# A change to a kernel

A Trainium2 kernel in raw Bass. Each change is traced through the code before it is run; then its result is given, and at the end why.

## The inputs

From the reference program:

~~~python
D_MODEL = 2048
BATCH = 1
SEQ = 512
DEPTH = 1
N_MIXERS = 4
D_FF = 4 * D_MODEL
EPS = 1e-6
NEG = -1e30
FORCE = 1e30
CONV_WIDTH = 31
NSA_HEADS = 16
NSA_HEAD_DIM = D_MODEL // NSA_HEADS
NSA_KV_GROUPS = 4
NSA_HPG = NSA_HEADS // NSA_KV_GROUPS
CMP_BLOCK = 32
CMP_STRIDE = 16
SEL_BLOCK = 64
SEL_TOPK = 16
WINDOW = 512
NSA_Q_CHUNK = 32
POOL_WINDOWS = (2, 4, 8, 16)
POOL_GROUPS = len(POOL_WINDOWS)
POOL_GROUP_DIM = D_MODEL // POOL_GROUPS
MLA_HEADS = 16
MLA_NOPE_DIM = 128
MLA_ROPE_DIM = 64
MLA_V_DIM = 128
MLA_Q_RANK = 512
MLA_KV_RANK = 256
ROPE_THETA = 10000.0
MLA_Q_CHUNK = 128
N_USES = tuple((DEPTH - m + N_MIXERS - 1) // N_MIXERS for m in range(N_MIXERS))
kernel_name = "hybrid_conv_nsa_pool_mla_trunk"
~~~

The reference program's inputs, by name, type and shape:

~~~text
x: float32 [1, 512, 2048]
c: float32 [1, 2048]
ada_w: float32 [1, 2048, 12288]
ada_b: float32 [1, 12288]
norm1_g: float32 [1, 2048]
norm2_g: float32 [1, 2048]
mlp_w1: float32 [1, 2048, 8192]
mlp_w2: float32 [1, 8192, 2048]
final_g: float32 [2048]
conv_w_in: float32 [1, 2048, 4096]
conv_b_in: float32 [1, 4096]
conv_w_dw: float32 [1, 31, 2048]
conv_b_dw: float32 [1, 2048]
conv_ln_g: float32 [1, 2048]
conv_ln_b: float32 [1, 2048]
conv_w_out: float32 [1, 2048, 2048]
conv_b_out: float32 [1, 2048]
nsa_w_q: float32 [0, 2048, 2048]
nsa_w_kv_cmp: float32 [0, 2048, 1024]
nsa_w_kv_slc: float32 [0, 2048, 1024]
nsa_w_kv_win: float32 [0, 2048, 1024]
nsa_cmp_pe: float32 [0, 2, 32, 128]
nsa_cmp_w1: float32 [0, 2, 32, 128, 128]
nsa_cmp_w2: float32 [0, 2, 128, 128]
nsa_w_gate: float32 [0, 2048, 48]
nsa_b_gate: float32 [0, 48]
nsa_w_o: float32 [0, 2048, 2048]
pool_w: float32 [0, 4, 512, 512]
pool_b: float32 [0, 2048]
pool_scale: float32 [0, 2048]
mla_w_dq: float32 [0, 2048, 512]
mla_q_norm_g: float32 [0, 512]
mla_w_uq: float32 [0, 512, 3072]
mla_w_dkv: float32 [0, 2048, 320]
mla_kv_norm_g: float32 [0, 256]
mla_w_uk: float32 [0, 256, 2048]
mla_w_uv: float32 [0, 256, 2048]
mla_w_o: float32 [0, 2048, 2048]
~~~

## The kernel

This version passes the check below. Parts that the changes do not touch are left out, as marked.

~~~python
from contextlib import ExitStack
import numpy as np
import concourse.bass as bass
from concourse import mybir
F32 = mybir.dt.float32
F32R = mybir.dt.float32r
ALU = mybir.AluOpType
ACT = mybir.ActivationFunctionType
ET = mybir.EngineType
P = 128
D = 2048
T = 512
KC = D // P
FF = 4 * D
BLK = 8
NBLK = FF // P // BLK
TAPS = 31
EPS = 1e-6
TILES = 16
U = TILES * P
RAW = 4
# ... lines 22 to 31 stand in the diff
COL, _n = {}, 0
for _name, _w in PARAMS:
    COL[_name] = _n
    _n += _w
NPAR = _n
def trunk_kernel(nc, xT, c, w, ada, par, out):
    x_d = xT.rearrange("(k p) t -> p k t", p=P)
    out_d = out.rearrange("(k p) t -> p k t", p=P)
    with ExitStack() as ctx:
        def sb(name, shape, dt=F32, scope=ctx):
            return scope.enter_context(nc.sbuf_tensor(name, shape, dt))
        def sem(name):
            return ctx.enter_context(nc.semaphore(name))
        xb = sb("xb", [P, KC * T])
        hhi = sb("hhi", [P, KC * T], F32R)
        hlo = sb("hlo", [P, KC * T], F32R)
        raw = sb("raw", [P, RAW, U])
        whi = sb("whi", [P, WS, U], F32R)
        wlo = sb("wlo", [P, WS, U], F32R)
        pr = sb("pr", [P, NPAR])
        mod = sb("mod", [P, ADA])
        modb = sb("modb", [P, ADA])
        b1p = sb("b1p", [P, 2 * KC])
        g1b = sb("g1b", [P, KC])
        rstd = sb("rstd", [P, T])
        ta = sb("ta", [P, T])
# ... lines 58 to 75 stand in the diff
            return buf[:, bass.ds(k * T + lo, n)]
        def col(name, k, n=1):
            return pr[:, bass.ds(COL[name] + k, n)]
        x_in = [sem(f"x_in{i}") for i in range(4)]
        xr_in = [sem(f"xr_in{i}") for i in range(4)]
        c_in, par_in = sem("c_in"), sem("par_in")
# ... lines 82 to 88 stand in the diff
        unit_done = sem("unit_done")
        ada_mul = sem("ada_mul")
        ada_used = sem("ada_used")
        small = sem("small")
        xsq_done = sem("xsq_done")
# ... lines 94 to 100 stand in the diff
        hhi_done = sem("hhi_done")
        hlo_done = sem("hlo_done")
        sig_done = sem("sig_done")
        glu_done = sem("glu_done")
        conv_done = sem("conv_done")
        csq_done = sem("csq_done")
        s1_done = sem("s1_done")
        s2_done = sem("s2_done")
        yg_done = sem("yg_done")
        x1_done = sem("x1_done")
        x1sq_done = sem("x1sq_done")
        ss1_done = sem("ss1_done")
        relu_done = sem("relu_done")
        dsq_done = sem("dsq_done")
        dhi_done = sem("dhi_done")
        dlo_done = sem("dlo_done")
# ... lines 117 to 126 stand in the diff
            eng.wait_ge(ada_in[a % 2], 16 * (a // 2 + 1) + 8 * off)
        @block.sync
        def _(sp):
            sp.dma_start(csb[:], c.partition_broadcast(P)).then_inc(c_in, 16)
            sp.dma_start(pr[:], par).then_inc(par_in, 16)
            for i in range(4):
                sp.dma_start(xb[:, 4 * i * T:4 * (i + 1) * T].rearrange("p (k t) -> p k t", t=T),
                             x_d[:, 4 * i:4 * i + 4, :]).then_inc(x_in[i], 16)
            def load_unit(q, off=0):
                if q >= RAW:
                    sp.wait_ge(wlo_done, q - RAW + 1 + off)
                sp.dma_start(raw[:, q % RAW:q % RAW + 1, :], w[:, bass.ds(q + off, 1), :]
                             ).then_inc(raw_in[q % RAW], 16)
            def load_ada(a, off=0):
                if a >= 2:
                    sp.wait_ge(ada_used, a - 1 + off)
                sp.dma_start(adar[:, a % 2:a % 2 + 1, :], ada[:, bass.ds(a + off, 1), :]
                             ).then_inc(ada_in[a % 2], 16)
            a = 0
            for q in range(A0, A1):
                for _ in range(4):
                    load_ada(a)
                    a += 1
                load_unit(q)
# ... lines 151 to 197 stand in the diff
                t = slice(tile * P, (tile + 1) * P)
                out = ps[:, bank, :]
                pe.matmul(out, whi[:, slot, t], xhi, start=first, stop=False, skip_group_check=True)
                pe.matmul(out, whi[:, slot, t], xlo, start=False, stop=False, skip_group_check=True)
                return pe.matmul(out, wlo[:, slot, t], xhi, start=False, stop=last, skip_group_check=True)
            def outer_unit(q, s, h0, i=None):
                i, first = (0, s == 0) if i is None else (i, False)
                pe.wait_ge(wlo_done, 2 * i + (q + s + 1))
                for kk in range(2):
                    k = 4 * i + (2 * s + kk)
                    pe.wait_ge(hlo_done, k + (h0 + 1))
                    for o in range(8):
                        last = product(o, s, 8 * kk + o, ch(hhi, k), ch(hlo, k), first and kk == 0, False)
                last.then_inc(unit_done, 1)
            def outer_units(q, h0):
                for s in range(2):
                    outer_unit(q, s, h0)
                with loop(ET.PE, 1, 4) as i:
                    for s in range(2):
                        outer_unit(q, s, h0, i)
            def inner_unit(slot, bank, seen):
                pe.wait_ge(wlo_done, seen)
# ... lines 220 to 230 stand in the diff
                for s in range(2):
                    pe.wait_ge(glu_done, 2 * i + (3 + s))
# ... lines 233 to 241 stand in the diff
                inner_unit(s, s, B1 + s + 1)
            with loop(ET.PE, 1, 4) as i:
                for s in range(2):
# ... lines 245 to 251 stand in the diff
                for nn in range(2):
                    for k in range(BLK):
                        if wait_hidden is not None and nn == 0:
                            pe.wait_ge(dlo_done, wait_hidden + (k + 1))
                        last = product(4 + 2 * (m % 2) + nn, m % 2, 8 * nn + k, ch(dhi, k), ch(dlo, k),
                                       k == 0, k == BLK - 1)
                last.then_inc(unit_done, 1)
            def w2_block(b):
                pe.wait_ge(x2_done, 16 * b + 1)
                pe.wait_ge(relu_done, 8 * b + 6)
                w2_unit(0, 16 * b + (W2_0 + 1), 8 * b)
                w2_unit(1, 16 * b + (W2_0 + 2))
                with loop(ET.PE, 1, 4) as i:
                    for s in range(2):
                        pe.wait_ge(x2_done, 16 * b + 4 * i + (2 * s - 1))
                        w2_unit(s, 16 * b + 2 * i + (W2_0 + s + 1))
            with loop(ET.PE, 0, NBLK - 1) as b:
                w2_block(b)
                with loop(ET.PE, 0, 4) as i:
                    for s in range(2):
                        pe.wait_ge(relu_done, 8 * b + 2 * i + (BLK + s - 1))
# ... lines 273 to 279 stand in the diff
                wait_raw(act, q, off)
# ... lines 281 to 304 stand in the diff
                act.activation(sig[:], ps[:, bank, :], ACT.Sigmoid, bias=col("b_in", c + KC)).then_inc(sig_done, 1)
            def c_square(c):
                act.wait_ge(conv_done, c + 2)
                act.wait_ge(s2_done, c + 1)
                act.activation(sq[:], ch(xb, c), ACT.Square).then_inc(csq_done, 1)
            split_hi(8)
            act.wait_ge(unit_done, A1)
            for c in range(4):
                sigmoid(c, 2 * c + 1, c)
                if c == 0:
                    split_hi(9)
            def ada_sum(a, off):
                act.wait_ge(ada_mul, a - 2 * KC + 1 + off)
                act.activation(adar[:, a % 2, :], adar[:, a % 2, :], ACT.Copy,
                               accum_out=mod[:, bass.ds(a + off, 1)]).then_inc(ada_used, 1)
            with loop(ET.Activation, 0, 6) as i:
                for s in range(2):
                    split_hi(A1 + 2 + 2 * s, 4 * i)
# ... lines 323 to 346 stand in the diff
                    act.wait_ge(x1_done, n)
                act.activation(sig[:], ps[:, bank, :], ACT.Identity, scale=modb[:, M_G1 + n:M_G1 + n + 1],
                               bias=g1b[:, n:n + 1]).then_inc(yg_done, 1)
            def x1_square(n):
                act.wait_ge(x1_done, n + 1)
                if n:
                    act.wait_ge(ss1_done, n)
                act.activation(sq[:], ch(xb, n), ACT.Square).then_inc(x1sq_done, 1)
            act.wait_ge(small, SMALL_G1)
            act.wait_ge(unit_done, B1)
            gated(0, 0)
            gated(1, 1)
            split_hi(B1 + 1)
            for n in range(2, 8):
                gated(n, n)
                x1_square(n - 2)
# ... lines 363 to 413 stand in the diff
            def chain(ins):
                steps[0] += 1
# ... lines 416 to 431 stand in the diff
                s = adar[:, a % 2, :]
                dve.scalar_tensor_tensor(s, s, 1.0, csb[:], ALU.mult, ALU.mult,
                                         accum_out=mod[:, bass.ds(a + off, 1)]).then_inc(ada_used, 1)
            def lo_part(k, n, src):
                dve.wait_ge(hhi_done, n + 1)
                dve.tensor_tensor(ch(hlo, k), src[:], f(ch(hhi, k)), ALU.subtract).then_inc(hlo_done, 1)
# ... lines 438 to 456 stand in the diff
                                  ALU.mult, ALU.add).then_inc(hf_ready, 1)
            a0_chunk(0)
            with loop(ET.DVE, 1, KC) as k:
                a0_chunk(k)
            lo_part(KC - 1, KC - 1, tb)
            steps[0] += KC
            n_small = 2 + 2 * KC
            def glu(c, bank):
                dve.wait_ge(sig_done, c + 1)
                dve.scalar_tensor_tensor(ch(xb, c), ps[:, bank, :], col("b_in", c), sig[:], ALU.add, ALU.mult
                                         ).then_inc(glu_done, 1)
            def conv(c, bank, n0):
                acc0 = ps[:, bank, :]
                def tap(j):
                    return col("w_dw", c * TAPS + j)
# ... lines 472 to 488 stand in the diff
                for s in range(2):
                    conv(2 * i + s, 4 + s, 2 * TAPS * i + (steps[0] + TAPS * s))
                    glu(2 * i + (4 + s), 2 * s)
            steps[0] += 12 * TAPS
            for c in range(12, KC):
# ... lines 494 to 569 stand in the diff
            dve.tensor_tensor(modb[:, M_SH2:M_SH2 + KC], mod[:, M_SH2:M_SH2 + KC], col("ada_b", M_SH2, KC), ALU.add
                              ).then_inc(small, 1)
            dve.wait_ge(small, SMALL_G1 + 2)
# ... lines 573 to 604 stand in the diff
            dve.wait_ge(ada_used, ADA)
            dve.tensor_tensor(modb[:, M_G2:M_G2 + KC], mod[:, M_G2:M_G2 + KC], col("ada_b", M_G2, KC), ALU.add
# ... lines 607 to 623 stand in the diff
                    if m == 0:
                        dve.wait_ge(x2_done, 16 * b + 1)
                    x2(m)
                    split_lo(W2_0 + m + 2, 16 * b)
                for j in range(BLK):
                    hidden_lo(BLK + j, 8 * b)
                    split_lo(W2_0 + BLK + j + 2, 16 * b)
            q = W2_0 + 16 * (NBLK - 1)
            for m in range(BLK):
                dve.wait_ge(unit_done, q + m + 1)
                if m == 0:
                    dve.wait_ge(x2_done, 16 * (NBLK - 1) + 1)
# ... lines 636 to 649 stand in the diff
                pool.wait_ge(whi_done, q + 1 + off)
                pool.tensor_tensor(wlo[:, q % WS, :], raw[:, q % RAW, :], f(whi[:, q % WS, :]), ALU.subtract
                                   ).then_inc(wlo_done, 1)
            def c_sums(c):
                pool.wait_ge(conv_done, c + 2)
                pool.wait_ge(s1_done, c + 1)
                pool.tensor_tensor(s1[:], s1[:], ch(xb, c), ALU.add).then_inc(s1_done, 1)
# ... lines 657 to 662 stand in the diff
                split_lo(q)
            pool.wait_ge(ada_used, 2 * KC)
            pool.wait_ge(cs_ready, 1)
            with loop(ET.Pool, 0, 6) as i:
# ... lines 667 to 679 stand in the diff
def _units(w_in, w_out, w1, w2):
    every = list(range(KC))
    in_cols = [h * KC + c for c in range(4) for h in range(2)]
    for j in range(8):
        yield _tiles(w_in, [2 * j, 2 * j + 1], in_cols)
    for c in range(4, KC):
# ... lines 686 to 691 left out
    for b in range(NBLK):
        for j in range(BLK):
            if b == 0:
                yield _tiles(w1, [2 * j, 2 * j + 1], list(range(8)))
            else:
                yield _tiles(w1, every, [BLK * b + j])
        rows = list(range(BLK * b, BLK * (b + 1)))
        for m in range(BLK):
            yield np.concatenate([_tiles(w2, rows, [2 * m + nn]) for nn in range(2)], axis=1)
def kernel(x, c, ada_w, ada_b, norm1_g, norm2_g, mlp_w1, mlp_w2, final_g, conv_w_in, conv_b_in, conv_w_dw,
# ... lines 702 to 704 left out
    def chunks(v):
        return np.asarray(v).reshape(-1, P).T
# ... lines 707 to 710 left out
    ada = np.ascontiguousarray(np.asarray(ada_w)[0].T.reshape(ADA, P, D)[order])
    dw = np.asarray(conv_w_dw)[0].T.reshape(KC, P, TAPS).transpose(1, 0, 2).reshape(P, -1)
    packed = {"ada_b": chunks(np.asarray(ada_b)[0])[:, order], "norm1_g": chunks(norm1_g), "norm2_g": chunks(norm2_g),
              "final_g": chunks(final_g), "b_in": chunks(conv_b_in), "b_dw": chunks(conv_b_dw),
              "ln_g": chunks(conv_ln_g), "ln_b": chunks(conv_ln_b), "b_out": chunks(conv_b_out), "w_dw": dw}
    arrays = {
        "xT": np.ascontiguousarray(np.asarray(x)[0].T),
# ... lines 718 to 720 left out
        "par": np.ascontiguousarray(np.concatenate([packed[name] for name, _ in PARAMS], axis=1)),
# ... lines 722 to 724 left out
    out = nc.dram_tensor("out", (D, T), F32, kind="ExternalOutput").ap()
# ... lines 726 to 728 left out
    return np.ascontiguousarray(r.results[0]["out"].T).reshape(1, T, D)
~~~

## The check

Each version is built for the chip and then run in the instruction-level simulator with its race detector on. The run must end, and the outputs must be finite and agree with the reference within bounds. A version can fail by a data race, a semaphore race, a deadlock, NaN or inf, wrong values, a read of memory that it has not written, or a refusal by the build. The simulator fills memory that was never written with NaN and refuses most reads of bytes that still belong to an earlier tile. The race detector takes semaphore waits and drains, with what follows from them, as order. Queue order serves between TensorE's matmuls and transposes, except in the row-tile case below; on another engine it does not order a compute instruction's write after an earlier compute instruction's read, whatever the distance. It also counts as data races, when nothing orders them, two engines on one PSUM bank and 32-partition quadrant, reads included; two matmuls from different row tiles of one tiling mode into one bank and quadrant; and two Pool instructions in which different Q7 cores both read or both write the same 16 partitions, the cores being counted from each operand's start partition. A wait on an engine's compute instruction covers its earlier compute instructions. Most reads of SBUF or PSUM bytes last written under another tensor's name are refused, padding included.

## Change 1, to the kernel above

~~~diff
--- before.py
+++ after.py
@@ -22,10 +22,11 @@
 WS = 2
 A0, A1, B0, B1, C0, W2_0 = 0, 8, 32, 40, 48, 56
 NUNITS = C0 + 2 * BLK * NBLK
-LO_POOL = B0 + 2
+LO_POOL = W2_0 + 2
 M_G1, M_SC2, M_SH2, M_G2 = 2 * KC, 3 * KC, 4 * KC, 5 * KC
 ADA = 6 * KC
-ADA_A1, ADA_B0, ADA_B1, ADA_C0 = 24, 12, 16, 12
+ADA_A1, ADA_B0, ADA_B1, ADA_C0 = 12, 18, 18, 16
+FIN_POOL = 11
 SMALL_G1 = 2 * KC + 4
 PARAMS = [("ada_b", ADA), ("norm1_g", KC), ("norm2_g", KC), ("final_g", KC), ("b_in", 2 * KC), ("b_dw", KC),
           ("ln_g", KC), ("ln_b", KC), ("b_out", KC), ("w_dw", KC * TAPS)]
@@ -58,18 +59,23 @@
         tb = sb("tb", [P, T])
         sq = sb("sq", [P, T])
         ssum = sb("ssum", [P, T])
-        ones = sb("ones", [P, P])
+        st = sb("st", [P, 16])
+        ones = sb("ones", [P, 1])
+        ident = sb("ident", [P, P])
+        dump = sb("dump", [P, 1])
         with ExitStack() as early:
             csb = sb("csb", [P, D], scope=early)
             adar = sb("adar", [P, 2, D], scope=early)
             sig = sb("sig", [P, T], scope=early)
-            acc1 = sb("acc1", [P, T], scope=early)
+            pacc = sb("pacc", [P, T], scope=early)
             s1 = sb("s1", [P, T], scope=early)
             s2 = sb("s2", [P, T], scope=early)
         dhi = sb("dhi", [P, BLK * T], F32R)
         dlo = sb("dlo", [P, BLK * T], F32R)
         ps = ctx.enter_context(nc.psum_tensor("ps", [P, 8, T], F32))
         mu = ssum
+        scaled, normed, silus = (ta, s1), (tb, s2), (sq, pacc)
+        relus, squares = (ta, tb), (sq, ssum)
         def f(ap):
             return ap.bitcast(F32)
         def ch(buf, k, lo=0, n=T):
@@ -82,7 +88,7 @@
         raw_in = [sem(f"raw_in{i}") for i in range(RAW)]
         ada_in = [sem(f"ada_in{i}") for i in range(2)]
         out_done = sem("out_done")
-        ones_set = sem("ones_set")
+        ones_set, ident_clear, ident_set = sem("ones_set"), sem("ident_clear"), sem("ident_set")
         cs_ready = sem("cs_ready")
         whi_done = sem("whi_done")
         wlo_done = sem("wlo_done")
@@ -94,7 +100,10 @@
         xsq_used = sem("xsq_used")
         stat_done = sem("stat_done")
         var_done = sem("var_done")
+        root_done = sem("root_done")
+        spread_done = sem("spread_done")
         rstd_done = sem("rstd_done")
+        warm = sem("warm")
         dv = sem("dv")
         ac = sem("ac")
         hf_ready = sem("hf_ready")
@@ -117,10 +126,14 @@
         x2_done = sem("x2_done")
         x2sq_done = sem("x2sq_done")
         ss2_done = sem("ss2_done")
-        fin_done = sem("fin_done")
+        fg_done = sem("fg_done")
+        fin_dve = sem("fin_dve")
+        fin_pool = sem("fin_pool")
         block = ctx.enter_context(nc.Block())
         def loop(eng, n0, n1):
             return nc.Fori(n0, n1, engines=(eng,))
+        def ada_share(n, j):
+            return (j + 1) * n // 8 - j * n // 8
         def wait_raw(eng, q, off=0):
             eng.wait_ge(raw_in[q % RAW], 16 * (q // RAW + 1) + (16 // RAW) * off)
         def wait_ada(eng, a, off=0):
@@ -151,47 +164,39 @@
             load_unit(A1)
             load_unit(A1 + 1)
             with loop(ET.SP, 0, 6) as i:
-                for s in (0, 2):
-                    load_unit(A1 + 2 + s, 4 * i)
-                    load_unit(A1 + 3 + s, 4 * i)
-                    load_ada(2 * KC + s, 4 * i)
-                    load_ada(2 * KC + s + 1, 4 * i)
+                for s in range(2):
+                    load_unit(A1 + 2 + 2 * s, 4 * i)
+                    load_unit(A1 + 3 + 2 * s, 4 * i)
+                    load_ada(2 * KC + s, 2 * i)
             a += ADA_A1
-            for j in range(8):
-                load_unit(B0 + 2 + j)
-                for _ in range(3 if j % 2 else 0):
-                    load_ada(a)
-                    a += 1
-                if j % 2 == 0 and j:
-                    g = j // 2 - 1
-                    sp.wait_ge(hf_ready, KC + 4 * g + 4)
-                    sp.dma_start(xb[:, 4 * g * T:4 * (g + 1) * T].rearrange("p (k t) -> p k t", t=T),
-                                 x_d[:, 4 * g:4 * g + 4, :]).then_inc(xr_in[g], 16)
-            g = 3
-            sp.wait_ge(hf_ready, KC + 4 * g + 4)
-            sp.dma_start(xb[:, 4 * g * T:4 * (g + 1) * T].rearrange("p (k t) -> p k t", t=T),
-                         x_d[:, 4 * g:4 * g + 4, :]).then_inc(xr_in[g], 16)
-            for j in range(8):
-                load_unit(B1 + 2 + j)
-                for _ in range(2):
-                    load_ada(a)
-                    a += 1
-            for j in range(8):
-                load_unit(C0 + 2 + j)
-                for _ in range(2 if j < 6 else 0):
-                    load_ada(a)
-                    a += 1
+            def x_again(g):
+                sp.wait_ge(hf_ready, KC + 4 * g + 4)
+                sp.dma_start(xb[:, 4 * g * T:4 * (g + 1) * T].rearrange("p (k t) -> p k t", t=T),
+                             x_d[:, 4 * g:4 * g + 4, :]).then_inc(xr_in[g], 16)
+            for q0, n_ada in ((B0, ADA_B0), (B1, ADA_B1), (C0, ADA_C0)):
+                for j in range(8):
+                    load_unit(q0 + 2 + j)
+                    for _ in range(ada_share(n_ada, j)):
+                        load_ada(a)
+                        a += 1
+                    if q0 == B0 and j % 2 and j > 1:
+                        x_again(j // 2 - 1)
+                if q0 == B0:
+                    x_again(3)
             assert a == ADA
             load_unit(W2_0 + 2)
             load_unit(W2_0 + 3)
             with loop(ET.SP, 1, (NUNITS - W2_0) // RAW) as i:
                 for q in range(RAW):
                     load_unit(W2_0 + q, 4 * i)
-            for n in range(0, KC, 2):
-                sp.wait_ge(fin_done, n + 2)
-                sp.dma_start(out_d[:, n:n + 2, :], xb[:, n * T:(n + 2) * T].rearrange("p (k t) -> p k t", t=T)
+            stores = [(fin_dve, n, min(2, FIN_POOL - n)) for n in range(0, FIN_POOL, 2)]
+            for i, n in enumerate(range(FIN_POOL, KC)):
+                stores.insert(2 * i + 1, (fin_pool, n, 1))
+            for done, n, m in stores:
+                sp.wait_ge(done, n + m - (FIN_POOL if done is fin_pool else 0))
+                sp.dma_start(out_d[:, n:n + m, :], xb[:, n * T:(n + m) * T].rearrange("p (k t) -> p k t", t=T)
                              ).then_inc(out_done, 16)
-            sp.wait_ge(out_done, 16 * (KC // 2))
+            sp.wait_ge(out_done, 16 * len(stores))
         @block.tensor
         def _(pe):
             def product(bank, slot, tile, xhi, xlo, first, last):
@@ -220,11 +225,23 @@
                 for k in range(KC):
                     last = product(bank, slot, k, ch(hhi, k), ch(hlo, k), k == 0, k == KC - 1)
                 last.then_inc(unit_done, 1)
+            def token_sums(bank, col0, src, start):
+                for j in range(T // P):
+                    last = pe.matmul(ps[:, bank, col0 + j:col0 + j + 1], src[:, j * P:(j + 1) * P], ones[:],
+                                     start=start and j == 0, stop=False, skip_group_check=True)
+                return last
+            def spread(bank, col0):
+                for j in range(T // P):
+                    last = pe.matmul(ps[:, bank, j * P:(j + 1) * P], st[:, col0 + j:col0 + j + 1].to_broadcast([P, P]),
+                                     ident[:], start=j == 0, stop=False, skip_group_check=True)
+                last.then_inc(spread_done, 1)
             pe.wait_ge(ones_set, 1)
             for k in range(KC):
                 pe.wait_ge(xsq_done, k + 1)
-                s = pe.matmul(ps[:, 7, :], ones[:], (sq if k % 2 else sig)[:], start=k == 0, stop=k == KC - 1)
-                s.then_inc(xsq_used, 1)
+                token_sums(6, 0, sq if k % 2 else sig, k == 0).then_inc(xsq_used, 1)
+            pe.wait_ge(ident_set, 1)
+            pe.wait_ge(root_done, 1)
+            spread(7, 8)
             pe.wait_ge(rstd_done, 1)
             outer_units(A0, 0)
             with loop(ET.PE, 0, 6) as i:
@@ -233,9 +250,12 @@
                     inner_unit(0, 2 * s, 4 * i + (A1 + 2 * s + 1))
                     inner_unit(1, 2 * s + 1, 4 * i + (A1 + 2 * s + 2))
             pe.wait_ge(s1_done, KC + 1)
-            pe.matmul(ps[:, 6, :], ones[:], s1[:], start=True, stop=True).then_inc(stat_done, 1)
+            token_sums(0, 0, s1, True)
             pe.wait_ge(s2_done, KC + 1)
-            pe.matmul(ps[:, 7, :], ones[:], s2[:], start=True, stop=True).then_inc(stat_done, 1)
+            token_sums(0, 4, s2, False).then_inc(stat_done, 1)
+            pe.wait_ge(root_done, 2)
+            spread(1, 8)
+            spread(2, 12)
             outer_units(B0, KC)
             for s in range(2):
                 pe.wait_ge(yg_done, s + 1)
@@ -245,7 +265,9 @@
                     pe.wait_ge(yg_done, 2 * i + (7 + s))
                     inner_unit(s, s, 2 * i + (B1 + s + 1))
             pe.wait_ge(ss1_done, KC)
-            pe.matmul(ps[:, 2, :], ones[:], ssum[:], start=True, stop=True).then_inc(stat_done, 1)
+            token_sums(2, 0, ssum, True).then_inc(stat_done, 1)
+            pe.wait_ge(root_done, 3)
+            spread(3, 8)
             outer_units(C0, 2 * KC)
             def w2_unit(m, seen, wait_hidden=None):
                 pe.wait_ge(wlo_done, seen)
@@ -273,7 +295,9 @@
                         inner_unit(s, s, 16 * b + 2 * i + (W2_0 + BLK + s + 1))
             w2_block(NBLK - 1)
             pe.wait_ge(ss2_done, KC)
-            pe.matmul(ps[:, 2, :], ones[:], ssum[:], start=True, stop=True).then_inc(stat_done, 1)
+            token_sums(0, 0, ssum, True).then_inc(stat_done, 1)
+            pe.wait_ge(root_done, 4)
+            spread(1, 8)
         @block.scalar
         def _(act):
             def split_hi(q, off=0):
@@ -281,24 +305,36 @@
                 if q >= WS:
                     act.wait_ge(unit_done, q - WS + 1 + off)
                 act.activation(whi[:, q % WS, :], raw[:, q % RAW, :], ACT.Copy).then_inc(whi_done, 1)
-            def root(n):
+            def preload(func):
+                act.wait_ge(ones_set, 1)
+                act.activation(dump[:], ones[:], func).then_inc(warm, 1)
+            def root(n, bank, mean_bank=None):
                 act.wait_ge(var_done, n)
-                act.activation(rstd[:], ta[:], ACT.Sqrt).then_inc(rstd_done, 1)
-            def h_hi(k, n):
+                act.activation(st[:, 8:12], st[:, 4:8], ACT.Sqrt).then_inc(root_done, 1)
+                if mean_bank is not None:
+                    preload(ACT.Silu)
+                act.wait_ge(spread_done, n + (n > 2))
+                act.activation(rstd[:], ps[:, bank, :], ACT.Copy).then_inc(rstd_done, 1)
+                if mean_bank is not None:
+                    act.wait_ge(spread_done, n + 1)
+                    act.activation(mu[:], ps[:, mean_bank, :], ACT.Copy).then_inc(rstd_done, 1)
+            def h_hi(k, n, src):
                 act.wait_ge(hf_ready, n + 1)
-                act.activation(ch(hhi, k), tb[:], ACT.Copy).then_inc(hhi_done, 1)
+                act.activation(ch(hhi, k), src[:], ACT.Copy).then_inc(hhi_done, 1)
             act.wait_ge(c_in, 16)
             act.activation(csb[:], csb[:], ACT.Silu).then_inc(cs_ready, 1)
+            preload(ACT.Sqrt)
             for k in range(KC):
                 act.wait_ge(x_in[k // 4], 16)
                 if k >= 2:
                     act.wait_ge(xsq_used, k - 1)
                 act.activation((sq if k % 2 else sig)[:], ch(xb, k), ACT.Square).then_inc(xsq_done, 1)
-            root(1)
+            root(1, 7)
+            preload(ACT.Sigmoid)
             for j in range(8):
-                h_hi(2 * j, 2 * j)
+                h_hi(2 * j, 2 * j, tb)
                 split_hi(j)
-                h_hi(2 * j + 1, 2 * j + 1)
+                h_hi(2 * j + 1, 2 * j + 1, tb)
             act.wait_ge(par_in, 16)
             def sigmoid(c, bank, n):
                 act.wait_ge(glu_done, n)
@@ -323,24 +359,28 @@
                     split_hi(A1 + 3 + 2 * s, 4 * i)
                     act.wait_ge(unit_done, 4 * i + (A1 + 2 * s + 2))
                     sigmoid(2 * i + (4 + s), 2 * s + 1, 2 * i + (4 + s))
-                    ada_sum(2 * KC + 2 * s, 4 * i)
-                    ada_sum(2 * KC + 2 * s + 1, 4 * i)
+                    ada_sum(2 * KC + s, 2 * i)
                     c_square(2 * i + s)
+            preload(ACT.Sqrt)
             for c in range(12, KC):
                 c_square(c)
-            root(2)
+            root(2, 1, 2)
             def z(k):
-                act.wait_ge(hf_ready, KC + k + 1)
-                act.wait_ge(hlo_done, KC + k)
-                act.activation(sq[:], tb[:], ACT.Silu, scale=col("ln_g", k), bias=col("ln_b", k)).then_inc(ac, 1)
-                act.wait_ge(ac, k + 1)
-                act.activation(ch(hhi, k), sq[:], ACT.Copy).then_inc(hhi_done, 1)
+                if k < KC:
+                    act.wait_ge(hf_ready, KC + k + 1)
+                    if k >= 2:
+                        act.wait_ge(hlo_done, KC + k - 1)
+                    act.activation(silus[k % 2][:], normed[k % 2][:], ACT.Silu, scale=col("ln_g", k),
+                                   bias=col("ln_b", k)).then_inc(ac, 1)
+                if k:
+                    act.wait_ge(ac, k)
+                    act.activation(ch(hhi, k - 1), silus[(k - 1) % 2][:], ACT.Copy).then_inc(hhi_done, 1)
             for k in range(4):
                 z(k)
             for j in range(7):
                 split_hi(B0 + 2 + j)
-                for k in (4 + 2 * j, 5 + 2 * j):
-                    if k < KC:
+                for k in range(4 * j + 4, 4 * j + 8):
+                    if k <= KC:
                         z(k)
             def gated(n, bank):
                 if n:
@@ -363,51 +403,62 @@
             x1_square(6)
             for j in range(8):
                 n = 8 + j
+                if j == 7:
+                    preload(ACT.Sqrt)
                 act.wait_ge(unit_done, B1 + j + 1)
                 gated(n, j % 2)
                 split_hi(B1 + j + 2)
                 x1_square(n - 1)
             x1_square(15)
-            root(3)
+            root(3, 3)
             for k in range(4):
-                h_hi(k, 2 * KC + k)
+                h_hi(k, 2 * KC + k, normed[k % 2])
             for j in range(7):
                 split_hi(C0 + 2 + j)
-                for k in (4 + 2 * j, 5 + 2 * j):
+                for k in range(4 * j + 4, 4 * j + 8):
                     if k < KC:
-                        h_hi(k, 2 * KC + k)
+                        h_hi(k, 2 * KC + k, normed[k % 2])
             def hidden(j, bank, off=0):
                 n = j + off
-                if j:
-                    act.wait_ge(dlo_done, n)
-                act.activation(ta[:], ps[:, bank, :], ACT.Relu).then_inc(relu_done, 1)
+                if j >= 2:
+                    act.wait_ge(dlo_done, n - 1)
+                act.activation(relus[j % 2][:], ps[:, bank, :], ACT.Relu).then_inc(relu_done, 1)
                 act.wait_ge(relu_done, n + 1)
-                act.activation(sq[:], ta[:], ACT.Square).then_inc(dsq_done, 1)
-                act.wait_ge(dsq_done, n + 1)
-                act.activation(ch(dhi, j % BLK), sq[:], ACT.Copy).then_inc(dhi_done, 1)
+                act.activation(squares[j % 2][:], relus[j % 2][:], ACT.Square).then_inc(dsq_done, 1)
+            def hidden_hi(j, off=0):
+                act.wait_ge(dsq_done, j + 1 + off)
+                act.activation(ch(dhi, j % BLK), squares[j % 2][:], ACT.Copy).then_inc(dhi_done, 1)
             act.wait_ge(ada_used, ADA)
             act.wait_ge(unit_done, W2_0)
-            hidden(0, 0)
-            split_hi(W2_0 + 1)
-            for j in range(1, BLK):
+            for j in range(BLK):
                 hidden(j, j)
+                if j:
+                    hidden_hi(j - 1)
+                if j == 3:
+                    split_hi(W2_0 + 1)
+            hidden_hi(BLK - 1)
             with loop(ET.Activation, 0, NBLK - 1) as b:
                 for m in range(BLK):
                     split_hi(W2_0 + m + 2, 16 * b)
                 for j in range(BLK):
                     act.wait_ge(unit_done, 16 * b + (W2_0 + BLK + j + 1))
                     hidden(BLK + j, j % 2, 8 * b)
+                    hidden_hi(BLK + j, 8 * b)
                     split_hi(W2_0 + BLK + j + 2, 16 * b)
             q = W2_0 + 16 * (NBLK - 1)
             for m in range(BLK):
                 if m < BLK - 2:
                     split_hi(q + m + 2)
+                if m == BLK - 2:
+                    preload(ACT.Sqrt)
                 for n in (2 * m, 2 * m + 1):
                     act.wait_ge(x2_done, 16 * (NBLK - 1) + n + 2)
-                    if n:
-                        act.wait_ge(ss2_done, n)
-                    act.activation(sq[:], ch(xb, n), ACT.Square).then_inc(x2sq_done, 1)
-            root(4)
+                    if n >= 2:
+                        act.wait_ge(ss2_done, n - 1)
+                    act.activation((ta if n % 2 else sq)[:], ch(xb, n), ACT.Square).then_inc(x2sq_done, 1)
+                    act.wait_ge(x2sq_done, n + 1)
+                    act.activation(ch(xb, n), ch(xb, n), ACT.Copy, scale=col("final_g", n)).then_inc(fg_done, 1)
+            root(4, 1)
         @block.vector
         def _(dve):
             steps = [0]
@@ -416,16 +467,16 @@
                 ins.then_inc(dv, 1)
                 dve.wait_ge(dv, steps[0])
             dve.memset(ones[:], 1.0).then_inc(ones_set, 1)
-            dve.memset(acc1[:, 0:1], 0.0).then_inc(conv_done, 1)
+            dve.memset(pacc[:, 0:1], 0.0).then_inc(conv_done, 1)
             dve.wait_ge(par_in, 16)
             dve.tensor_scalar(b1p[:, 0:KC], pr[:, COL["ada_b"]:COL["ada_b"] + 2 * KC:2], 1.0, None, ALU.add
                               ).then_inc(small, 1)
             dve.tensor_scalar(b1p[:, KC:2 * KC], col("ada_b", M_SC2, KC), 1.0, None, ALU.add).then_inc(small, 1)
             def variance(bank):
-                chain(dve.tensor_scalar(tb[:], ps[:, bank, :], 1.0 / D, EPS, ALU.mult, ALU.add))
-                dve.reciprocal(ta[:], tb[:]).then_inc(var_done, 1)
+                chain(dve.tensor_scalar(st[:, 0:4], ps[:, bank, 0:4], 1.0 / D, EPS, ALU.mult, ALU.add))
+                dve.reciprocal(st[:, 4:8], st[:, 0:4]).then_inc(var_done, 1)
             dve.wait_ge(xsq_used, KC)
-            variance(7)
+            variance(6)
             dve.wait_ge(cs_ready, 1)
             def ada_reduce(a, off=0):
                 wait_ada(dve, a, off)
@@ -438,19 +489,24 @@
             def a0_chunk(k):
                 first = isinstance(k, int)
                 ada_reduce(0, 2 * k)
-                if not first:
-                    lo_part(k - 1, k - 1, tb)
-                ada_reduce(1, 2 * k)
                 if first:
                     dve.wait_ge(rstd_done, 1)
+                else:
+                    dve.wait_ge(hf_ready, k)
                 dve.tensor_tensor(ta[:], ch(xb, k), rstd[:], ALU.mult).then_inc(dv, 1)
-                dve.wait_ge(ada_used, 2 * k + 2)
+                ada_reduce(1, 2 * k)
+                dve.wait_ge(ada_used, 2 * k + 1)
                 dve.wait_ge(small, 2 * k + 2)
                 dve.scalar_tensor_tensor(modb[:, bass.ds(2 * k, 1)], mod[:, bass.ds(2 * k, 1)],
                                          b1p[:, bass.ds(k, 1)], col("norm1_g", k), ALU.add, ALU.mult
                                          ).then_inc(small, 1)
+                if not first:
+                    lo_part(k - 1, k - 1, tb)
+                dve.wait_ge(ada_used, 2 * k + 2)
                 dve.tensor_tensor(modb[:, bass.ds(2 * k + 1, 1)], mod[:, bass.ds(2 * k + 1, 1)],
                                   col("ada_b", 2 * k + 1), ALU.add).then_inc(small, 1)
+                if not first:
+                    dve.wait_ge(hlo_done, k)
                 dve.wait_ge(small, 2 * k + 4)
                 dve.wait_ge(dv, k + (steps[0] + 1))
                 dve.tensor_scalar(tb[:], ta[:], modb[:, bass.ds(2 * k, 1)], modb[:, bass.ds(2 * k + 1, 1)],
@@ -472,17 +528,17 @@
                 dve.wait_ge(glu_done, c + 1)
                 dve.tensor_scalar(acc0, ch(xb, c), tap(30), col("b_dw", c), ALU.mult, ALU.add).then_inc(dv, 1)
                 dve.wait_ge(conv_done, c + 1)
-                dve.tensor_scalar(acc1[:, 1:T], ch(xb, c, 0, T - 1), tap(29), None, ALU.mult).then_inc(dv, 1)
+                dve.tensor_scalar(pacc[:, 1:T], ch(xb, c, 0, T - 1), tap(29), None, ALU.mult).then_inc(dv, 1)
                 n = 2
                 for j in range(28, -1, -1):
                     s = TAPS - 1 - j
-                    acc = acc1[:, s:T] if j % 2 else acc0[:, s:T]
+                    acc = pacc[:, s:T] if j % 2 else acc0[:, s:T]
                     dve.wait_ge(dv, n0 + (n - 1))
                     dve.scalar_tensor_tensor(acc, ch(xb, c, 0, T - s), tap(j), acc, ALU.mult, ALU.add
                                              ).then_inc(dv, 1)
                     n += 1
                 dve.wait_ge(dv, n0 + n)
-                dve.tensor_tensor(ch(xb, c), acc0, acc1[:], ALU.add).then_inc(conv_done, 1)
+                dve.tensor_tensor(ch(xb, c), acc0, pacc[:], ALU.add).then_inc(conv_done, 1)
             for c in range(4):
                 glu(c, 2 * c)
             with loop(ET.DVE, 0, 6) as i:
@@ -494,76 +550,66 @@
                 conv(c, 4 + c % 2, steps[0])
                 steps[0] += TAPS
             dve.wait_ge(stat_done, 1)
-            chain(dve.tensor_scalar(mu[:], ps[:, 6, :], 1.0 / D, None, ALU.mult))
-            chain(dve.tensor_tensor(ta[:], mu[:], mu[:], ALU.mult))
-            dve.wait_ge(stat_done, 2)
-            chain(dve.scalar_tensor_tensor(tb[:], ps[:, 7, :], 1.0 / D, ta[:], ALU.mult, ALU.subtract))
-            chain(dve.tensor_scalar(tb[:], tb[:], 0.0, EPS, ALU.max, ALU.add))
-            dve.reciprocal(ta[:], tb[:]).then_inc(var_done, 1)
-            dve.wait_ge(ada_used, 2 * KC + ADA_A1)
+            chain(dve.tensor_scalar(st[:, 12:16], ps[:, 0, 0:4], 1.0 / D, None, ALU.mult))
+            chain(dve.tensor_tensor(st[:, 0:4], st[:, 12:16], st[:, 12:16], ALU.mult))
+            chain(dve.scalar_tensor_tensor(st[:, 0:4], ps[:, 0, 4:8], 1.0 / D, st[:, 0:4], ALU.mult, ALU.subtract))
+            chain(dve.tensor_scalar(st[:, 0:4], st[:, 0:4], 0.0, EPS, ALU.max, ALU.add))
+            dve.reciprocal(st[:, 4:8], st[:, 0:4]).then_inc(var_done, 1)
+            def z(k):
+                if k < KC:
+                    if k >= 2:
+                        dve.wait_ge(hf_ready, KC + k - 1)
+                    dve.tensor_tensor(scaled[k % 2][:], ch(xb, k), mu[:], ALU.subtract).then_inc(dv, 1)
+                    steps[0] += 1
+                if k >= 2:
+                    lo_part(k - 2, KC + k - 2, silus[k % 2])
+                if k < KC:
+                    dve.wait_ge(dv, steps[0])
+                    dve.tensor_tensor(normed[k % 2][:], scaled[k % 2][:], rstd[:], ALU.mult).then_inc(hf_ready, 1)
+            def split_lo(q, off=0):
+                dve.wait_ge(whi_done, q + 1 + off)
+                dve.tensor_tensor(wlo[:, q % WS, :], raw[:, q % RAW, :], f(whi[:, q % WS, :]), ALU.subtract
+                                  ).then_inc(wlo_done, 1)
+            dve.wait_ge(rstd_done, 3)
+            a = 2 * KC + ADA_A1
+            for k in range(KC + 2):
+                z(k)
+                if k % 2:
+                    ada_reduce(a)
+                    a += 1
+            while a < 2 * KC + ADA_A1 + ADA_B0:
+                ada_reduce(a)
+                a += 1
+            dve.wait_ge(ada_used, M_SC2)
             dve.tensor_tensor(modb[:, M_G1:M_G1 + KC], mod[:, M_G1:M_G1 + KC], col("ada_b", M_G1, KC), ALU.add
                               ).then_inc(small, 1)
             dve.wait_ge(small, n_small + 1)
             dve.tensor_tensor(g1b[:], modb[:, M_G1:M_G1 + KC], col("b_out", 0, KC), ALU.mult).then_inc(small, 1)
             assert n_small + 2 == SMALL_G1
-            def z(k):
-                dve.wait_ge(hf_ready, KC + k)
-                chain(dve.tensor_tensor(ta[:], ch(xb, k), mu[:], ALU.subtract))
-                if k:
-                    lo_part(k - 1, KC + k - 1, sq)
-                dve.tensor_tensor(tb[:], ta[:], rstd[:], ALU.mult).then_inc(hf_ready, 1)
-            def split_lo(q, off=0):
-                dve.wait_ge(whi_done, q + 1 + off)
-                dve.tensor_tensor(wlo[:, q % WS, :], raw[:, q % RAW, :], f(whi[:, q % WS, :]), ALU.subtract
-                                  ).then_inc(wlo_done, 1)
-            dve.wait_ge(rstd_done, 2)
-            for k in range(4):
-                z(k)
-            a = 2 * KC + ADA_A1
-            dve.wait_ge(wlo_done, LO_POOL)
-            for j in range(7):
-                for k in (4 + 2 * j, 5 + 2 * j):
-                    if k < KC:
-                        z(k)
-                if j == 5:
-                    lo_part(KC - 1, 2 * KC - 1, sq)
-                if j:
-                    split_lo(B0 + 1 + j)
-                if j % 2:
-                    for _ in range(3):
-                        ada_reduce(a)
-                        a += 1
-            split_lo(B0 + 8)
             def x1(n):
                 dve.wait_ge(yg_done, n + 1)
                 dve.wait_ge(xr_in[n // 4], 16)
                 dve.tensor_tensor(ch(xb, n), sig[:], ch(xb, n), ALU.add).then_inc(x1_done, 1)
-            def add_squares(n, done, seen, base):
-                dve.wait_ge(seen, base + n + 1)
+            def add_squares(n, done, seen, src=sq):
+                dve.wait_ge(seen, n + 1)
                 if n == 0:
-                    dve.tensor_copy(ssum[:], sq[:]).then_inc(done, 1)
+                    dve.tensor_copy(ssum[:], src[:]).then_inc(done, 1)
                 else:
                     dve.wait_ge(done, n)
-                    dve.tensor_tensor(ssum[:], ssum[:], sq[:], ALU.add).then_inc(done, 1)
+                    dve.tensor_tensor(ssum[:], ssum[:], src[:], ALU.add).then_inc(done, 1)
             x1(0)
             x1(1)
-            split_lo(B1 + 1)
             for n in range(2, 8):
                 x1(n)
-                add_squares(n - 2, ss1_done, x1sq_done, 0)
-            add_squares(6, ss1_done, x1sq_done, 0)
-            for _ in range(3):
-                ada_reduce(a)
-                a += 1
+                add_squares(n - 2, ss1_done, x1sq_done)
+            add_squares(6, ss1_done, x1sq_done)
             for j in range(8):
+                for _ in range(ada_share(ADA_B1, j)):
+                    ada_reduce(a)
+                    a += 1
                 x1(8 + j)
-                split_lo(B1 + j + 2)
-                add_squares(7 + j, ss1_done, x1sq_done, 0)
-                if j < 7:
-                    for _ in range(2):
-                        ada_reduce(a)
-                        a += 1
-            add_squares(15, ss1_done, x1sq_done, 0)
+                add_squares(7 + j, ss1_done, x1sq_done)
+            add_squares(15, ss1_done, x1sq_done)
             dve.wait_ge(ada_used, M_G2)
             dve.scalar_tensor_tensor(modb[:, M_SC2:M_SC2 + KC], mod[:, M_SC2:M_SC2 + KC], 1.0, b1p[:, KC:2 * KC],
                                      ALU.mult, ALU.add).then_inc(small, 1)
@@ -573,32 +619,28 @@
             dve.tensor_tensor(modb[:, M_SC2:M_SC2 + KC], modb[:, M_SC2:M_SC2 + KC], col("norm2_g", 0, KC), ALU.mult
                               ).then_inc(small, 1)
             dve.wait_ge(small, SMALL_G1 + 3)
-            dve.wait_ge(stat_done, 3)
+            dve.wait_ge(stat_done, 2)
             variance(2)
             def h2(k):
-                dve.wait_ge(hf_ready, 2 * KC + k)
-                chain(dve.tensor_tensor(ta[:], ch(xb, k), rstd[:], ALU.mult))
-                if k:
-                    lo_part(k - 1, 2 * KC + k - 1, tb)
-                    dve.wait_ge(hlo_done, 2 * KC + k)
-                dve.tensor_scalar(tb[:], ta[:], modb[:, M_SC2 + k:M_SC2 + k + 1], modb[:, M_SH2 + k:M_SH2 + k + 1],
-                                  ALU.mult, ALU.add).then_inc(hf_ready, 1)
-            dve.wait_ge(rstd_done, 3)
-            for k in range(4):
+                if k < KC:
+                    if k >= 2:
+                        dve.wait_ge(hf_ready, 2 * KC + k - 1)
+                    dve.tensor_tensor(scaled[k % 2][:], ch(xb, k), rstd[:], ALU.mult).then_inc(dv, 1)
+                    steps[0] += 1
+                if k >= 2:
+                    lo_part(k - 2, 2 * KC + k - 2, normed[k % 2])
+                if k < KC:
+                    dve.wait_ge(dv, steps[0])
+                    if k >= 2:
+                        dve.wait_ge(hlo_done, 2 * KC + k - 1)
+                    dve.tensor_scalar(normed[k % 2][:], scaled[k % 2][:], modb[:, M_SC2 + k:M_SC2 + k + 1],
+                                      modb[:, M_SH2 + k:M_SH2 + k + 1], ALU.mult, ALU.add).then_inc(hf_ready, 1)
+            dve.wait_ge(rstd_done, 4)
+            for k in range(KC + 2):
                 h2(k)
-            for j in range(7):
-                for k in (4 + 2 * j, 5 + 2 * j):
-                    if k < KC:
-                        h2(k)
-                if j == 5:
-                    lo_part(KC - 1, 3 * KC - 1, tb)
-                if j:
-                    split_lo(C0 + 1 + j)
-                for _ in range(2):
-                    if a < ADA:
-                        ada_reduce(a)
-                        a += 1
-            split_lo(C0 + 8)
+                if k % 2 and a < ADA:
+                    ada_reduce(a)
+                    a += 1
             while a < ADA:
                 ada_reduce(a)
                 a += 1
@@ -607,17 +649,16 @@
                               ).then_inc(x2_done, 1)
             def hidden_lo(j, off=0):
                 dve.wait_ge(dhi_done, j + 1 + off)
-                dve.tensor_tensor(ch(dlo, j % BLK), sq[:], f(ch(dhi, j % BLK)), ALU.subtract).then_inc(dlo_done, 1)
+                dve.tensor_tensor(ch(dlo, j % BLK), squares[j % 2][:], f(ch(dhi, j % BLK)), ALU.subtract).then_inc(dlo_done, 1)
             def x2(m, off=0):
                 for nn in range(2):
                     n = 2 * m + nn
                     dve.scalar_tensor_tensor(ch(xb, n), ps[:, 4 + 2 * (m % 2) + nn, :],
                                              modb[:, M_G2 + n:M_G2 + n + 1], ch(xb, n), ALU.mult, ALU.add
                                              ).then_inc(x2_done, 1)
-            hidden_lo(0)
-            split_lo(W2_0 + 1)
-            for j in range(1, BLK):
+            for j in range(BLK):
                 hidden_lo(j)
+            dve.wait_ge(wlo_done, LO_POOL)
             with loop(ET.DVE, 0, NBLK - 1) as b:
                 for m in range(BLK):
                     dve.wait_ge(unit_done, 16 * b + (W2_0 + m + 1))
@@ -636,14 +677,14 @@
                 x2(m)
                 if m < BLK - 2:
                     split_lo(q + m + 2)
-                add_squares(2 * m, ss2_done, x2sq_done, 0)
-                add_squares(2 * m + 1, ss2_done, x2sq_done, 0)
-            dve.wait_ge(stat_done, 4)
-            variance(2)
-            dve.wait_ge(rstd_done, 4)
-            for n in range(KC):
-                dve.scalar_tensor_tensor(ch(xb, n), ch(xb, n), col("final_g", n), rstd[:], ALU.mult, ALU.mult
-                                         ).then_inc(fin_done, 1)
+                add_squares(2 * m, ss2_done, x2sq_done, sq)
+                add_squares(2 * m + 1, ss2_done, x2sq_done, ta)
+            dve.wait_ge(stat_done, 3)
+            variance(0)
+            dve.wait_ge(fg_done, KC)
+            dve.wait_ge(spread_done, 5)
+            for n in range(FIN_POOL):
+                dve.tensor_tensor(ch(xb, n), ch(xb, n), ps[:, 1, :], ALU.mult).then_inc(fin_dve, 1)
         @block.gpsimd
         def _(pool):
             def split_lo(q, off=0):
@@ -657,6 +698,10 @@
                 pool.wait_ge(csq_done, c + 1)
                 pool.wait_ge(s2_done, c + 1)
                 pool.tensor_tensor(s2[:], s2[:], sq[:], ALU.add).then_inc(s2_done, 1)
+            pool.memset(ident[:], 0.0).then_inc(ident_clear, 1)
+            pool.wait_ge(ident_clear, 1)
+            pool.affine_select(out=ident[:], in_=ident[:], compare_op=ALU.not_equal, fill=1.0, base=0,
+                               pattern=[[-1, P]], channel_multiplier=1).then_inc(ident_set, 1)
             pool.memset(s1[:], 0.0).then_inc(s1_done, 1)
             pool.memset(s2[:], 0.0).then_inc(s2_done, 1)
             for q in range(A0, A1 + 2):
@@ -667,13 +712,17 @@
                 for s in range(2):
                     split_lo(A1 + 2 + 2 * s, 4 * i)
                     split_lo(A1 + 3 + 2 * s, 4 * i)
-                    for a in (2 * KC + 2 * s, 2 * KC + 2 * s + 1):
-                        wait_ada(pool, a, 4 * i)
-                        pool.tensor_tensor(adar[:, a % 2, :], adar[:, a % 2, :], csb[:], ALU.mult
-                                           ).then_inc(ada_mul, 1)
+                    wait_ada(pool, 2 * KC + s, 2 * i)
+                    pool.tensor_tensor(adar[:, s, :], adar[:, s, :], csb[:], ALU.mult).then_inc(ada_mul, 1)
                     c_sums(2 * i + s)
             for c in range(12, KC):
                 c_sums(c)
+            for q in range(B0 + 2, LO_POOL):
+                split_lo(q)
+            pool.wait_ge(fg_done, KC)
+            pool.wait_ge(rstd_done, 5)
+            for n in range(FIN_POOL, KC):
+                pool.tensor_tensor(ch(xb, n), ch(xb, n), rstd[:], ALU.mult).then_inc(fin_pool, 1)
 def _tiles(m, rows, cols):
     t = m.reshape(m.shape[0] // P, P, m.shape[1] // P, P)[rows][:, :, cols]
     return t.transpose(1, 0, 2, 3).reshape(P, -1)
~~~

### Trace

1. Hunks in order.
- Constants: `LO_POOL = W2_0 + 2` = 58, ADA shares 12/18/18/16, `FIN_POOL = 11`.
- Buffers: `st`, `ones` [P,1], `ident`, `dump`; `pacc` replaces `acc1`; pairs (ta,s1), (tb,s2), (sq,pacc), (ta,tb), (sq,ssum).
- Semaphores: ident_*, root_done, spread_done, warm, fg_done, fin_dve, fin_pool.
- SP: ada loads, `x_again`, stores.
- PE: `token_sums` and `spread` on banks 6/7, 0/1/2, 2/3, 0/1.
- ACT: `preload`, `root`, `z`, `hidden`/`hidden_hi`, final_g scaling.
- DVE: variance on `st`, a0 order, paired z and h2, no `split_lo` before the W2 phase, final multiply for n<11.
- Pool: `ident`, one ada per half trip, `split_lo` up to 57, final multiply for n>=11.

2. Space. xb, hhi, hlo, raw, whi, wlo take 163840 bytes; early 8192+16384+4·2048 = 32768; rstd, ta, tb, sq, ssum 10240; pr 736·4 = 2944; mod and modb 768; b1p and g1b 192. The sum is 210752. New small tensors add 64+4+512+4 = 584, giving 211336 against about 212,800, so padding of a few words fits.

3. Does `token_sums` give the right sums? The stationary `src[:, j*P:(j+1)*P]` against `ones[:]` gives [128,1], token on partition. `start` only at j == 0 of k == 0 clears the bank's bits, so columns 1–3 overwrite once and then add; the Trainium skill's PSUM page describes this idiom. Columns 4–7 of bank 0 use start False after the s1 start, so they overwrite. `spread` broadcasts a column of `st` as stationary against `ident`, so out[m,n] = st[n]. Values are correct. `ident` is written by Pool's memset and affine_select and PE waits `ident_set`.

4. Semaphore counts in `root`. Calls wait spread_done 1; 2 and 3; 4; 5, matching five spreads. rstd_done reaches 1, 3, 4, 5; DVE waits 1, 3, 4 and Pool 5. stat_done is 1, 2, 3, matching DVE. PE's waits root_done 1–4 match.

5. a0 chunk. `ta` is rewritten after hf_ready k, `tb` after hlo_done k. First wait ada_used 2k+1 covers reduction 2k, the second 2k+2. small reaches 2k+4. Unit j is loaded after ada 4j+3, which needs ada_used 4j+2, reached in chunk 2j before ACT's split. No cycle.

6. A1 loop. Pool, SP and ACT use ada 32+s+2i, last 43. adar slot s matches parity; `ada_mul` wait is s+1+2i. DVE's removed ada_used wait is replaced by rstd_done 3, which follows ACT's last `ada_sum`.

7. z pairs. k=2: ACT waits hlo_done 17, from DVE lo_part(0), which needs hhi_done 17 from ACT z(1); this advances. k=16: ACT only copies chunk 15; DVE k=17 does lo_part(15). Slots of scaled are guarded by hf_ready, normed by lo_part's hhi_done, silus by hlo_done. s1, s2, sq are released through stat_done; pacc by conv_done.

8. Is there a deadlock in SP's B0 order? Shares are 2,2,2,3,2,2,2,3 = 18, ada 44–61. At j=3, ada 50 needs ada_used 49, made at DVE k=9, which needs ACT z(8), after split_hi(35), loaded at j=1. At j=7 unit 41 needs wlo_done 38, unit 37. B1 (62–79) at step j needs unit 38+j split, done four ACT steps earlier. C0 (80–95): ada 88 at k=17 needs unit 50 split after ACT h_hi(3). All progress.

9. `dump` is written by repeated preloads with `warm` never awaited. Between each pair of preloads ACT waits on chains covering the earlier one, for example xsq_done to PE to spread_done 1, or csq to var_done. Ordered.

10. h2 and overlay. `normed` is (tb, s2); `h_hi` reads it and lo_part awaits hhi_done. dhi starts after ada_used 96 and unit_done 56, so csb and adar are idle. dlo over s1 and s2 follows dhi_done, after ACT's h_hi reads.

11. hidden. j=2 waits dlo_done 1; hidden_lo(0) needs hidden_hi(0), issued at j=1. squares[j%2] is freed by dlo_done j-1, relus by dsq waits. In the loop at b=0, j=0 waits dlo_done 7. wlo_done passes from Pool to DVE at 58, where DVE waits before its first split. Good.

12. Last block. n=0: Square to sq, wait x2sq_done 1, scale xb in place. n=15: waits ss2_done 14. fg_done ends at 16. Stores: six DVE ones (last m=1) and five Pool ones; waits 2..11 and 1..5 agree.

13. Tail PSUM bank 1. PE ends with `spread(1, 8)`, spread_done 5. ACT: `act.wait_ge(spread_done, n + (n > 2))` = 5, then `act.activation(rstd[:], ps[:, bank, :], ACT.Copy)` reads bank 1, all partitions, incrementing rstd_done to 5. DVE: `dve.wait_ge(fg_done, KC)`, `dve.wait_ge(spread_done, 5)`, then `dve.tensor_tensor(ch(xb, n), ch(xb, n), ps[:, 1, :], ALU.mult)`. Does anything order them? fg_done 16 precedes ACT's copy in its queue; spread_done comes from PE. DVE never waits rstd_done 5, and ACT waits nothing from fin_dve. Both reads are released by the same increment. The Trainium skill's PSUM page says ScalarE-read against VectorE-read on one bank and quadrant collides. The check counts reads too.

14. Forecast. Earlier roots are free of this: DVE uses SBUF copies after rstd_done. Step 13 is unordered on every schedule and lies at the run's end; nothing earlier was found to fail. A PSUM bank conflict, a data race, is expected.

Verdict before the run: it fails with a data race (chance of passing: 4 in 100).

### Result

The version failed with a data race.

~~~text
PsumBankConflict: PSUM bank conflict (core 0): Activation READ(ps) and the earlier DVE READ(ps) both use PSUM bank 1, partitions 0-31, and nothing orders them: the earlier instruction is DVE instruction #1178 and engine Activation is only synchronized with DVE instructions through #1167.
Prior Instruction I-5010 : DVE TensorTensor out=[dt.float32@xb_set+5120:[[8192, 128], [1, 512]]] in=[dt.float32@xb_set+5120:[[8192, 128], [1, 512]], dt.float32@ps_set+512:[[4096, 128], [1, 512]]] op=AluOpType.mult  update:S[fin_dve]++1
Current Instruction I-3258 : ACT Activation wait:S[spread_done]>=5 out=[dt.float32@rstd_set:[[512, 128], [1, 512]]] in=[dt.float32@ps_set+512:[[4096, 128], [1, 512]], 0, 1, 0] func=ActivationFunctionType.Copy  update:S[rstd_done]++1
~~~

## Trying a fix

Step 13 found this fault. I-3258 is `root(4, 1)`'s copy of bank 1. DVE #1178, I-5010, multiplies chunk 10 (5120 / 512), the last of eleven; #1167 is then the reciprocal behind `var_done`. DVE must wait for the copy: `rstd_done` 5, which Pool already awaits.

~~~diff
--- before.py
+++ after.py
@@ -683,5 +683,5 @@
             variance(0)
             dve.wait_ge(fg_done, KC)
-            dve.wait_ge(spread_done, 5)
+            dve.wait_ge(rstd_done, 5)
             for n in range(FIN_POOL):
                 dve.tensor_tensor(ch(xb, n), ch(xb, n), ps[:, 1, :], ALU.mult).then_inc(fin_dve, 1)
~~~

`rstd_done` counts 1, 3, 4, 5 over the four roots, so 5 means that ACT's last read of bank 1 is complete, and with it `spread_done` 5. All eleven DVE reads then follow it. ACT's copy needs nothing from `fin_dve`, so no cycle arises, and no space or other count moves. Earlier roots let DVE read only SBUF copies. The remaining risk is a fault in the last multiplies or stores, or in the values, and it looks small. Chance of passing: 93 in 100.

The patched version passed the check.

The run confirms that bank 1's two readers are now ordered and that no other fault follows; it shows nothing of a chip, since the patched version was not run on one. The patch cures the fault. It gives up the overlap of ACT's copy with DVE's eleven multiplies. The words "must wait for the copy" go too far: a second `spread` into another bank would serve too. No other printed place needs mending.

## Why change 1 failed

The deciding rule, from the check's text and the Trainium skill's PSUM page, is that two engines must not access one bank and quadrant unordered, reads included. The earlier kernel was protected because its final multiply took SBUF `rstd` after `rstd_done`, with no ACT read of PSUM beside it.

A chip would be harmed where the reads overlap: the PSUM page measured ScalarE-read with VectorE-read raising `PSUM_COLLISION`, mostly with wrong data. This kernel was not run on a chip.

The trace in hindsight. The forecast was right, and step 13 decided it. The recount confirms 211336 bytes against about 212,800, five spreads, `rstd_done` at 1, 3, 4 and 5, and `ada_used` 49 reached at k=9. The pass of the patched version, which differs from the failing one in one wait, settles under the checker the doubts closed in steps 2, 8, 9 and 10 on space, the SP order, `dump` and the overlay. The trace named no second fault.

To carry over. When a change makes an engine read a PSUM bank directly that another engine also copies out, check that one reader is ordered after the other's completion, directly or through another engine, or that the two read different banks or quadrants; a shared wait on the producer orders neither reader against the other.
